# A change to a kernel

A Trainium2 kernel in Tile for eight cores. Each change is traced through the code before it is run; then its result is given, and at the end why.

## The inputs

From the reference program:

~~~python
D_MODEL = 1024
BATCH = 1
SEQ = 256
DEPTH = 2
HEAD_DIM = 64
MLA_HEADS = 6
MLA_NOPE = 64
MLA_ROPE = 32
MLA_V = 64
MLA_Q_RANK = 256
MLA_KV_RANK = 128
ROPE_THETA = 10000.0
MLA_Q_BLOCK = 128
MOBA_HEADS = 6
MOBA_BLOCK = 256
MOBA_TOPK = 3
MOBA_Q_CHUNK = 32
DIL_PATTERNS = ((128, 1), (512, 4), (2048, 16))
DIL_GROUP_HEADS = 4
DIL_HEADS = DIL_GROUP_HEADS * len(DIL_PATTERNS)
N_ALIBI = DIL_HEADS + MOBA_HEADS
N_BRANCHES = 3
D_FF = 2816
NORM_EPS = 1e-6
NEG_INF = -1e30
MLA_IN = MLA_Q_RANK + MLA_KV_RANK + MLA_ROPE
MOBA_IN = 3 * MOBA_HEADS * HEAD_DIM
DIL_IN = 3 * DIL_HEADS * HEAD_DIM
GATE_IN = N_BRANCHES * D_MODEL
IN_COLS = MLA_IN + MOBA_IN + DIL_IN + GATE_IN
MLA_OUT = MLA_HEADS * MLA_V
MOBA_OUT = MOBA_HEADS * HEAD_DIM
DIL_OUT = DIL_GROUP_HEADS * HEAD_DIM
kernel_name = 'hybrid_mla_moba_dilated_block'
_drawn_inputs = setup_float32
def setup_float32(seed: int = 0) -> dict:
    key = jax.random.key(0)
    ks = jax.random.split(key, 20)
    def nrm(k, shape, fan_in):
        return jax.random.normal(k, shape, jnp.float32) * (fan_in ** -0.5)
    def gain(k, shape):
        return 1.0 + 0.01 * jax.random.normal(k, shape, jnp.float32)
    return {
        'x': jax.random.normal(ks[0], (BATCH, SEQ, D_MODEL), jnp.float32),
        'ffn1_norm': gain(ks[1], (DEPTH, D_MODEL)),
        'ffn1_w_gate': nrm(ks[2], (DEPTH, D_MODEL, D_FF), D_MODEL),
        'ffn1_w_up': nrm(ks[3], (DEPTH, D_MODEL, D_FF), D_MODEL),
        'ffn1_w_down': nrm(ks[4], (DEPTH, D_FF, D_MODEL), D_FF),
        'mix_norm': gain(ks[5], (DEPTH, D_MODEL)),
        'w_in': nrm(ks[6], (DEPTH, D_MODEL, IN_COLS), D_MODEL),
        'q_norm': gain(ks[7], (DEPTH, MLA_Q_RANK)),
        'w_uq': nrm(ks[8], (DEPTH, MLA_Q_RANK, MLA_HEADS * (MLA_NOPE + MLA_ROPE)), MLA_Q_RANK),
        'kv_norm': gain(ks[9], (DEPTH, MLA_KV_RANK)),
        'w_ukv': nrm(ks[10], (DEPTH, MLA_KV_RANK, MLA_HEADS * (MLA_NOPE + MLA_V)), MLA_KV_RANK),
        'w_br_mla': nrm(ks[11], (DEPTH, MLA_OUT, D_MODEL), MLA_OUT),
        'w_br_moba': nrm(ks[12], (DEPTH, MOBA_OUT, D_MODEL), MOBA_OUT),
        'w_br_dil': nrm(ks[13], (DEPTH, DIL_OUT, D_MODEL), DIL_OUT),
        'w_out': nrm(ks[14], (DEPTH, D_MODEL, D_MODEL), D_MODEL),
        'ffn2_norm': gain(ks[15], (DEPTH, D_MODEL)),
        'ffn2_w_gate': nrm(ks[16], (DEPTH, D_MODEL, D_FF), D_MODEL),
        'ffn2_w_up': nrm(ks[17], (DEPTH, D_MODEL, D_FF), D_MODEL),
        'ffn2_w_down': nrm(ks[18], (DEPTH, D_FF, D_MODEL), D_FF),
        'final_norm': gain(ks[19], (D_MODEL,)),
    }
def setup_float32(seed=0):
    import zlib
    import numpy as np
    out = dict(_drawn_inputs(seed))
    spreads = {}
    factors = {'ffn1_norm': 8.0,
     'mix_norm': 8.0,
     'q_norm': 8.0,
     'kv_norm': 8.0,
     'ffn2_norm': 8.0,
     'final_norm': 5.682}
    for name, (base, spread) in spreads.items():
        noise = np.random.default_rng([zlib.crc32(name.encode()), seed]).standard_normal(out[name].shape)
        drawn = base * np.exp(spread * noise) if base else spread * noise
        out[name] = jnp.asarray(drawn.astype(out[name].dtype))
    for name, factor in factors.items():
        out[name] = (out[name] * factor).astype(out[name].dtype)
    return out
def setup_inputs():
    return {k: jnp.asarray(v).astype(jnp.bfloat16) for k, v in setup_float32(0).items()}
~~~

## The kernel

This version passes the check below. Parts that the changes do not touch are left out, as marked.

~~~python
import numpy as np
import ml_dtypes
import concourse.bass as bass
from concourse import mybir
F32 = mybir.dt.float32
F16 = mybir.dt.float16
BF = mybir.dt.bfloat16
I32 = mybir.dt.int32
A = mybir.AluOpType
AF = mybir.ActivationFunctionType
AX = mybir.AxisListType.X
NCORE = 8
GROUPS = [list(range(8))]
T = 128
STREAMS = (0, 1)
ALL8 = ("core_a", "core_b", "hbm")
EPS = 1e-6
ENGINES = {mybir.EngineType.PE, mybir.EngineType.Activation, mybir.EngineType.DVE, mybir.EngineType.Pool}
NEG = -1e30
def input_shard_spec():
    col = (None, None, ALL8)
    return {
        "ffn1_w_gate": col, "ffn1_w_up": col, "ffn1_w_down": col,
        "ffn2_w_gate": col, "ffn2_w_up": col, "ffn2_w_down": col,
        "w_br_mla": col, "w_br_moba": col, "w_br_dil": col, "w_out": col,
    }
class Cols:
    def __init__(self):
        self.n = 0
        self.at = {}
    def add(self, name, width):
        self.at[name] = (self.n, self.n + width)
        self.n += width
def _tables():
    bf = ml_dtypes.bfloat16
    slopes = (2.0 ** (-8.0 * np.arange(1, 19, dtype=np.float32) / 18)).astype(np.float32)
    pos = np.arange(256)
    dist = (pos[:, None] - pos[None, :]).astype(np.float32)
    cb = Cols()
    for n, w in (("iq", 384), ("ik2", 192), ("ik3", 64), ("ikr", 96), ("ikrr", 96), ("iv1", 192), ("iv4", 192), ("oq", 1), ("ok", 1),
                 ("bh0", 384), ("bl0", 384), ("bh1", 768), ("bl1", 768)):
        cb.add(n, w)
    cf = Cols()
    for n, w in (("fm", 1), ("epsz", 2), ("qs", 1), ("pen", 9), ("flag", 9), ("one", 8), ("rope", 1024)):
        cf.add(n, w)
    tb = np.zeros((8, 128, cb.n), np.float32)
    tf = np.zeros((8, 128, cf.n), np.float32)
    offs = np.zeros((8, 16), np.int32)
    inv = 10000.0 ** (-np.arange(0, 32, 2, dtype=np.float32) / 32)
    ang = pos[:, None].astype(np.float32) * inv[None, :]
    cos, sin = np.cos(ang).T.astype(np.float32), np.sin(ang).T.astype(np.float32)
    cos, sin = np.concatenate([cos, cos]), np.concatenate([sin, sin])
    for r in range(8):
        B = lambda n: tb[r][:, cb.at[n][0]:cb.at[n][1]]
        Fl = lambda n: tf[r][:, cf.at[n][0]:cf.at[n][1]]
        mla = r in (4, 5)
        for u in range(3):
            ok = dist >= 0
            if mla:
                b = np.where(ok, 0.0, NEG)
            else:
                if r < 4:
                    s = slopes[u * 4 + r]
                    ok = [ok & (dist <= 128), ok & (dist % 4 == 0), ok & (dist % 16 == 0)][u]
                else:
                    s = slopes[12 + 3 * (r - 6) + u]
                b = np.where(ok, -s * dist, NEG)
            b = b.astype(np.float32)
            hi = b.astype(bf).astype(np.float32)
            lo = np.where(b > -1e29, b - hi, 0.0)
            B("bh0")[:, u * 128:(u + 1) * 128] = hi[:128, :128]
            B("bl0")[:, u * 128:(u + 1) * 128] = lo[:128, :128]
            B("bh1")[:, u * 256:(u + 1) * 256] = hi[128:]
            B("bl1")[:, u * 256:(u + 1) * 256] = lo[128:]
        i64 = np.arange(64)
        i16 = np.arange(16)
        if not mla:
            iq = B("iq").reshape(128, 2, 3, 64)
# ... lines 79 to 127 left out
        if mla:
            offs[r, :7] = [0, step, 256, 192, 448, 288 * (r - 4), 384 * (r - 4)]
        else:
            offs[r, :7] = [q[0], step, k[0], v[2], v[0], 0, 0]
    return tb.astype(bf), tf, offs, cb.at, cf.at
def kernel(tc, ins, outs):
    nc = tc.nc
    tb_np, tf_np, offs_np, CB, CF = _tables()
    tb_d = nc.inline_tensor(tb_np, name="tabb")
    tf_d = nc.inline_tensor(tf_np, name="tabf")
    offs_d = nc.inline_tensor(offs_np, name="taboff")
    id_np = np.eye(128, dtype=np.float32)
# ... lines 140 to 142 left out
    with ExitStack() as es:
        cpool = es.enter_context(tc.sbuf_pool(name="const", bufs=1))
        wpool = es.enter_context(tc.sbuf_pool(name="w", bufs=1))
        rpool = es.enter_context(tc.sbuf_pool(name="recv", bufs=1))
        work = es.enter_context(tc.sbuf_pool(name="work", bufs=2))
        pp = es.enter_context(tc.psum_pool(name="ps", bufs=7))
        es.enter_context(tc.manual_schedule(engines=ENGINES))
        def psum(name):
            return pp.tile([128, 512], F32, name=name, tag="b")
        wbank = es.enter_context(tc.psum_pool(name="psw", bufs=1)).tile([128, 512], F32, name="wbank")
        ot_off = cpool.tile([1, 16], I32, name="ot")
        pid_a = nc.scalar.partition_id()
        nc.scalar.dma_start(out=ot_off[:], in_=offs_d[bass.ds(pid_a, 1), :])
        xo_in = cpool.tile([128, 2, 128], BF, name="xo_in")
# ... lines 157 to 160 left out
        def wdma(out, in_, us):
            i = nc.sync.dma_start(out=out, in_=in_)
            ins_ = i.ins
            if pace[0]:
                tot = 0.0
                for prev, c in reversed(chain):
                    tot += c
                    if tot >= 2.2:
                        tc.add_manual_dep(ins_, prev.name,
                                          mybir.DependencyInfo(mybir.DependencyClass.Sync, mybir.DependencyReason.DATA),
                                          reason="pace")
                        break
            chain.append((ins_, us))
            return i
        idb = cpool.tile([128, 128], BF, name="idb")
        idh = cpool.tile([128, 128], F16, name="idh")
        nrm1 = cpool.tile([16, 128], BF, name="nrm1")
        nrm = cpool.tile([46, 128], BF, name="nrm")
        tb = cpool.tile([128, tb_np.shape[2]], BF, name="tb")
        tf = cpool.tile([128, tf_np.shape[2]], F32, name="tf")
        xin = [work.tile([128, 1024], BF, name=f"xin{s}", tag="out_t") for s in STREAMS]
# ... lines 182 to 184 left out
        rows = {"ffn1_norm": 0}
# ... lines 186 to 193 left out
        def load_rest():
            for v in ("mix_norm", "ffn2_norm", "final_norm", "q_norm", "kv_norm"):
                src = ins[v].rearrange("(c f) -> c f", f=128) if v == "final_norm" else ins[v].rearrange("l (c f) -> (l c) f", f=128)
                k = src.shape[0]
                nc.sync.dma_start(out=nrm[rows[v] - 16:rows[v] - 16 + k, :], in_=src)
            pid = nc.sync.partition_id()
            wdma(tf[:], tf_d[bass.ds(pid, 1)].rearrange("o p f -> (o p) f"), 1.6)
            nc.sync.dma_start(out=xo_in[:], in_=x3[:, :, bass.ds(pid * 128, 128)])
            for c0, c1 in ((0, CB["bh0"][0]), (CB["bh0"][0], CB["bh1"][0]), (CB["bh1"][0], tb_np.shape[2])):
                wdma(tb[:, c0:c1], tb_d[bass.ds(pid, 1)].rearrange("o p f -> (o p) f")[:, c0:c1], (c1 - c0) / 1400)
            pace[0] = True
        W = [dict(), dict()]
        def load_ffn(l, f):
            wg = wpool.tile([128, 8, 352], BF, name="wg", tag="wg", bufs=3)
            wu = wpool.tile([128, 8, 352], BF, name="wu", tag="wu", bufs=3)
            wda = wpool.tile([128, 8, 2, 128], BF, name="wda", tag="wda", bufs=3)
            wdb = wpool.tile([96, 8, 128], BF, name="wdb", tag="wdb", bufs=3)
            g = ins[f"{f}_w_gate"][l].rearrange("(c p) d -> p c d", p=128)
            u = ins[f"{f}_w_up"][l].rearrange("(c p) d -> p c d", p=128)
            for c in range(0, 8, 4):
                wdma(wg[:, c:c + 4, :], g[:, c:c + 4, :], 1.1)
            if l == 0 and f == "ffn1":
                nc.sync.dma_start(out=idh[:], in_=idh_d[:, :])
            for c in range(0, 8, 4):
                wdma(wu[:, c:c + 4, :], u[:, c:c + 4, :], 1.1)
            if l == 0 and f == "ffn1":
                nc.sync.dma_start(out=xin[1][:], in_=x3[:, 1, :])
            d = ins[f"{f}_w_down"][l].rearrange("(r j) d -> r j d", r=8)
            for r in range(0, 8, 4):
                wdma(wda[:, r:r + 4], d[r:r + 4, :256].rearrange("r (p c) d -> p r c d", c=2), 0.8)
            wdma(wdb[:], d[:, 256:].rearrange("r p d -> p r d"), 1.1)
            if l == 0 and f == "ffn1":
                load_rest()
            W[l][f] = (wg, wu, wda, wdb)
        def tbs(n):
            return tb[:, CB[n][0]:CB[n][1]]
        def tfs(n, p0=0, p1=128):
            return tf[p0:p1, CF[n][0]:CF[n][1]]
        offs = []
        def load_tables():
            his = (1760, 256, 2528, 3808, 3296, 288, 384)
            v = [nc.sync.value_load(ot_off[0:1, i:i + 1], min_val=0, max_val=h) for i, h in enumerate(his)]
            q0, step, k0, v2, v0, uq, kv = v
            offs.extend([q0, q0 + step, q0 + step * 2, v2, k0, k0 + step, k0 + step * 2, v0, v0 + step, uq, kv])
        def load_mix(l):
            w = {}
            wuq = wpool.tile([128, 2, 288], BF, name="wuq", tag="wuq", bufs=2)
            wdma(wuq[:], ins["w_uq"][l].rearrange("(c p) d -> p c d", p=128)[:, :, bass.ds(offs[9], 288)], 0.43)
            wkv = wpool.tile([128, 3, 128], BF, name="wkv", tag="wkv", bufs=2)
            wdma(wkv[:].rearrange("p u e -> p (u e)"), ins["w_ukv"][l][:, bass.ds(offs[10], 384)], 0.3)
            w1 = wpool.tile([128, 8, 9, 64], BF, name="w1", tag="w1", bufs=2)
# ... lines 245 to 248 left out
            wgt = wpool.tile([128, 3, 8, 128], BF, name="wgt", tag="wgt", bufs=2)
            for b in range(3):
                wdma(wgt[:, b], wi[:, :, bass.ds(pid * 128 + (3872 + b * 1024), 128)], 1.46)
            bra = wpool.tile([128, 8, 128], BF, name="bra", tag="bra", bufs=2)
            brb = wpool.tile([64, 8, 128], BF, name="brb", tag="brb", bufs=2)
# ... lines 254 to 261 left out
            wo = wpool.tile([128, 8, 128], BF, name="wo", tag="wo", bufs=2)
# ... lines 263 to 265 left out
        def build_mix(l):
            w = W[l]["mix"]
            wuq, wkv = w["wuq"], w["wkv"]
            mq = wpool.tile([128, 2, 3, 64], F16, name="mq", tag="mq", bufs=2)
            mqr = wpool.tile([128, 2, 3, 32], F16, name="mqr", tag="mqr", bufs=2)
            mqrr = wpool.tile([128, 2, 3, 32], F16, name="mqrr", tag="mqrr", bufs=2)
            mk2 = wpool.tile([128, 3, 64], F16, name="mk2", tag="mk2", bufs=2)
            mv2 = wpool.tile([128, 3, 64], F16, name="mv2", tag="mv2", bufs=2)
            G = wpool.tile([128, 3], F32, name="G", tag="G", bufs=2)
            r = rows["q_norm"] + 2 * l
            nc.vector.tensor_scalar(G[:, 0:2], gT[:, r:r + 2], tfs("fm"), None, op0=A.mult)
            r = rows["kv_norm"] + l
            nc.vector.tensor_scalar(G[:, 2:3], gT[:, r:r + 1], tfs("fm"), None, op0=A.mult)
            iq = tbs("iq").rearrange("p (c u e) -> p c u e", c=2, u=3)
            for c in range(2):
                wq = wuq[:, c, :].rearrange("p (u e) -> p u e", u=3)
                nc.vector.scalar_tensor_tensor(mq[:, c], wq[:, :, 0:64], G[:, c:c + 1], iq[:, c], op0=A.mult, op1=A.add)
                nc.vector.tensor_scalar(mqr[:, c], wq[:, :, 64:96], G[:, c:c + 1], None, op0=A.mult)
            nc.vector.scalar_tensor_tensor(mk2[:], wkv[:, :, 0:64], G[:, 2:3],
                                           tbs("ik2").rearrange("p (u e) -> p u e", u=3), op0=A.mult, op1=A.add)
            nc.vector.tensor_scalar(mv2[:], wkv[:, :, 64:128], G[:, 2:3], None, op0=A.mult)
            m6 = mqr[:].rearrange("p c u e -> p (c u) e")
            r6 = mqrr[:].rearrange("p c u e -> p (c u) e")
            nc.vector.tensor_scalar(r6[:, :, 0:16], m6[:, :, 16:32], -1.0, None, op0=A.mult)
            nc.vector.tensor_copy(r6[:, :, 16:32], m6[:, :, 0:16])
            w.update(mq=mq, mqr=mqr, mqrr=mqrr, mk2=mk2, mv2=mv2)
        onesb = cpool.tile([128, 128], BF, name="onesb")
        nc.vector.memset(onesb[:], 1.0)
        onesh = cpool.tile([128, 128], F16, name="onesh")
        nc.vector.memset(onesh[:], 1.0)
        ones8 = cpool.tile([8, 1], F32, name="ones8")
        nc.vector.memset(ones8[:], 1.0 / 1024)
        eps8 = cpool.tile([128, 1], F32, name="eps8")
        nc.vector.memset(eps8[:], EPS / 8)
        mhalf = cpool.tile([128, 2], F32, name="mhalf")
        nc.vector.memset(mhalf[:], -0.5)
        id8 = cpool.tile([128, 128], F16, name="id8")
        id2 = cpool.tile([128, 128], F16, name="id2")
        xr = [[rpool.tile([128, 8, T], F16, name=f"xr{s}{i}") for i in range(2)] for s in STREAMS]
        sr = [[rpool.tile([128, 8], F32, name=f"sr{s}{i}") for i in range(2)] for s in STREAMS]
        hra = [rpool.tile([128, 8, 2, T], F16, name=f"hra{s}") for s in STREAMS]
        hrb = [rpool.tile([96, 8, T], F16, name=f"hrb{s}") for s in STREAMS]
        ara = [rpool.tile([128, 8, T], F16, name=f"ara{s}") for s in STREAMS]
        arb = [rpool.tile([64, 8, T], F16, name=f"arb{s}") for s in STREAMS]
        mr = [rpool.tile([128, 8, T], F16, name=f"mr{s}") for s in STREAMS]
        allr = [t[:] for s in STREAMS for t in (*xr[s], *sr[s], hra[s], hrb[s], ara[s], arb[s], mr[s])]
        xhi = [cpool.tile([128, T], F16, name=f"xhi{s}") for s in STREAMS]
        xlo = [cpool.tile([128, T], F16, name=f"xlo{s}") for s in STREAMS]
        KN = cpool.tile([64, 3, 256], F16, name="KN")
        KR = cpool.tile([96, 256], F16, name="KR")
        V = cpool.tile([128, 2, 192], F16, name="V")
        load_ffn(0, "ffn1")
        gps = pp.tile([128, 64], BF, name="gps", tag="b")
        gT = cpool.tile([128, 62], F32, name="gT")
        gown = cpool.tile([128, 7], F32, name="gown")
# ... lines 321 to 327 left out
        sem_i = [0]
        def bcast(dst, src, rep):
            sem = cc.sems[sem_i[0]]
            sem_i[0] += 1
            inc = cc.remote_dma_broadcast_einops(dst, src, remote_sem=sem, repeat=rep)
            cc.wait_inc(sem, inc, acquire=[dst])
        def keep_warm(n):
            for _ in range(n):
                nc.tensor.matmul(wbank[:, :128], lhsT=onesb[:], rhs=idb[:], start=True, stop=True)
        X = [None, None]
        R = [None, None]
        rcol = [None, None]
        def rstd_col(v, eps, k, name):
            r = work.tile([128, k], F32, name=f"rc{name}", tag=f"rc{name}", bufs=4)
            if eps is None:
                nc.vector.tensor_reduce(r[:], v, axis=AX, op=A.add)
            else:
                nc.vector.tensor_scalar(r[:], v, eps, None, op0=A.add)
            nc.gpsimd.tensor_tensor(r[:], r[:], mhalf[:, :k], op=A.pow)
            return r
        def stats_mm(s):
            pass
        def stats_col(s):
            rcol[s] = rstd_col(ST[s][:], None, 1, f"x{s}")
        def stats_spread(s):
            dg = work.tile([128, 128], F16, name="dgr", tag="dgr", bufs=3)
            nc.vector.tensor_scalar(dg[:], idh[:], rcol[s][:], None, op0=A.mult)
            o = psum("sp")
            nc.tensor.matmul(o[:, :T], lhsT=onesh[:], rhs=dg[:], start=True, stop=True)
            R[s] = work.tile([128, T], F32, name="R", tag="R", bufs=4)
            nc.scalar.copy(R[s][:], o[:, :T])
        QRs = [cpool.tile([96, 3, T], F16, name=f"QR{s}") for s in STREAMS]
        for s in STREAMS:
            nc.vector.memset(QRs[s][:], 0.0)
        ST = [None, None]
        xcount = [0, 0]
        def init_x(s):
            if s == 0:
                nc.tensor.transpose(gps[:, 0:16], nrm1[:], idb[:16, :16])
                nc.vector.tensor_copy(gT[:, 0:16], gps[:, 0:16])
            xg = xr[s][1]
            for hlf in range(2):
                xt = pp.tile([128, 4, T], BF, name="xt", tag="b")
                for c in range(4):
                    nc.tensor.transpose(xt[:, c, :], xin[s][:, (hlf * 4 + c) * 128:(hlf * 4 + c + 1) * 128], idb[:])
                if hlf == 0:
                    nc.vector.tensor_tensor(xg[:, 0:4, :], xt[:], gT[:, 0:4].unsqueeze(2).to_broadcast([128, 4, T]), op=A.mult)
                else:
                    for c in range(4):
                        nc.scalar.activation(xg[:, 4 + c, :], xt[:, c, :], AF.Copy, scale=gT[:, 4 + c:5 + c])
            X[s] = xg
        def init_stats(s):
            sqx = work.tile([128, 1024], BF, name="sqx", tag="sqx", bufs=1)
            ssc = work.tile([128, 1], F32, name="ssc", tag="ssc")
            nc.scalar.activation(sqx[:], xin[s][:], AF.Square, scale=1.0 / 32, accum_out=ssc[:])
            rcol[s] = rstd_col(ssc[:], EPS, 1, f"x{s}")
        def init_rest():
            nc.vector.tensor_scalar(id8[:], idh[:], 0.125, None, op0=A.mult)
            nc.vector.tensor_scalar(id2[:], idh[:], 2.0, None, op0=A.mult)
            for s in STREAMS:
                xp = pp.tile([128, T], BF, name="xp", tag="b")
# ... lines 389 to 391 left out
            gp2 = pp.tile([128, 64], BF, name="gp2", tag="b")
            nc.tensor.transpose(gp2[:, :46], nrm[:], idb[:46, :46])
            nc.vector.tensor_copy(gT[:, 16:62], gp2[:, :46])
            gsel = cpool.tile([128, 7, 8], F32, name="gsel")
# ... lines 396 to 398 left out
        def update_x(s, y, coef, grow):
            xs = work.tile([128, T], F16, name="xs", tag="xs", bufs=4)
            nc.vector.tensor_scalar(xs[:], y[:], gown[:, grow:grow + 1], coef, op0=A.mult, op1=A.mult)
            sq = work.tile([128, T], BF, name="sqo", tag="sqo", bufs=4)
            nc.scalar.activation(sq[:], y[:], AF.Square, scale=coef)
            i = xcount[s] % 2
            xcount[s] += 1
            bcast(xr[s][i][:], xs[:], "R p f -> S p R f")
            keep_warm(10)
            pst = psum("pst")
            nc.tensor.matmul(pst[:, 0:1], lhsT=sq[:], rhs=onesb[:, 0:1], start=True, stop=True)
            st = work.tile([128, 1], F32, name="st", tag="st", bufs=4)
            nc.scalar.activation(st[:], pst[:, 0:1], AF.Identity, bias=eps8[:], scale=1.0 / 1024)
            bcast(sr[s][i][:].unsqueeze(2), st[:], "R p f -> S p R f")
            X[s] = xr[s][i]
            ST[s] = sr[s][i]
            nc.scalar.activation(xhi[s][:], y[:], AF.Copy, scale=coef)
            nc.vector.scalar_tensor_tensor(xlo[s][:], y[:], coef, xhi[s][:], op0=A.mult, op1=A.subtract)
        def seed_y(s, ident):
            y = psum("y")[:, :T]
            nc.tensor.matmul(y[:], lhsT=ident[:], rhs=xhi[s][:], start=True, stop=False)
            nc.tensor.matmul(y[:], lhsT=ident[:], rhs=xlo[s][:], start=False, stop=False)
            return y
        U = [None, None]
        def up_gate(l, f, s, first=False):
            wg, wu, wda, wdb = W[l][f]
            x = X[s]
            pa, pu, pu2 = psum("pa"), psum("pu"), psum("pu2")
            def chunk(w, p, c, o):
                lh = w[:, :, 0:256].rearrange("p k (j c) -> p k c j", c=2)[:, :, c, :] if c < 2 else w[:, :, 256:352]
                for k in range(8):
                    nc.tensor.matmul(p[:128 if c < 2 else 96, o * T:(o + 1) * T], lhsT=lh[:, k, :], rhs=x[:, k, :],
                                     start=k == 0, stop=k == 7)
            chunk(wg, pa, 0, 0)
            if not first:
                stats_mm(s)
                stats_col(s)
            chunk(wg, pa, 1, 1)
            chunk(wg, pa, 2, 2)
            stats_spread(s)
            U[s] = (chunk, wu, pa, pu, pu2)
        def up_up(s):
            chunk, wu, pa, pu, pu2 = U[s]
            chunk(wu, pu, 0, 0)
            chunk(wu, pu, 1, 1)
            chunk(wu, pu2, 2, 0)
        def up_act(s):
            chunk, wu, pa, pu, pu2 = U[s]
            G = []
            for grp in range(2):
                nch, P, c0 = (2, 128, 0) if grp == 0 else (1, 96, 2)
                Rb = R[s][:P].unsqueeze(1).to_broadcast([P, nch, T])
                sh = [P, nch, T]
                av = work.tile(sh, F32, name="av", tag=f"av{grp}")
                th = work.tile(sh, F32, name="th", tag=f"th{grp}")
                ar = work.tile(sh, F32, name="ar", tag=f"ar{grp}")
                nc.vector.tensor_tensor(av[:], pa[:P, c0 * T:(c0 + nch) * T].rearrange("p (c t) -> p c t", c=nch), Rb, op=A.mult)
                nc.scalar.activation(th[:], av[:], AF.Tanh, scale=0.5)
                G.append((nch, P, Rb, av, th, ar))
            for grp in range(2):
                nch, P, Rb, av, th, ar = G[grp]
                nc.vector.tensor_tensor(ar[:], av[:], Rb, op=A.mult)
            U[s] = U[s] + (G,)
        def up_h(s):
            chunk, wu, pa, pu, pu2, G = U[s]
            for grp in range(2):
                nch, P, Rb, av, th, ar = G[grp]
                h = work.tile([P, nch, T], F16, name="h", tag=f"h{grp}")
                nc.vector.scalar_tensor_tensor(ar[:], th[:], 1.0, ar[:], op0=A.add, op1=A.mult)
                p = (pu if grp == 0 else pu2)[:P, :nch * T].rearrange("p (c t) -> p c t", c=nch)
                nc.vector.scalar_tensor_tensor(h[:], p, 1.0 / 32, ar[:], op0=A.mult, op1=A.mult)
                if grp == 0:
                    bcast(hra[s][:], h[:], "R p c f -> S p R c f")
                else:
                    bcast(hrb[s][:], h[:, 0, :], "R p f -> S p R f")
        def ffn_down(l, f, s, grow):
            wg, wu, wda, wdb = W[l][f]
            y = seed_y(s, id8)
            for c in range(2):
                for r in range(8):
                    nc.tensor.matmul(y[:], lhsT=wda[:, r, c, :], rhs=hra[s][:, r, c, :], start=False, stop=False)
            for r in range(8):
                nc.tensor.matmul(y[:], lhsT=wdb[:, r, :], rhs=hrb[s][:, r, :], start=False, stop=r == 7)
            update_x(s, y, 8.0, grow)
        st_ = [dict(), dict()]
        def mix_a(l, s):
            w = W[l]["mix"]
            x = X[s]
            w1 = w["w1"]
            za, zb = psum("za"), psum("zb")
            def chunk(c, b0):
                o = za[:, c * T:(c + 1) * T] if c < 3 else zb[:, (c - 3) * T:(c - 2) * T]
                for k in range(8):
                    nc.tensor.matmul(o, lhsT=w1[:, k, b0:b0 + 2, :].rearrange("p b e -> p (b e)"), rhs=x[:, k, :],
                                     start=k == 0, stop=k == 7)
            chunk(0, 0)
            stats_mm(s)
            stats_col(s)
            chunk(1, 2)
            chunk(2, 4)
            stats_spread(s)
            yield
            chunk(3, 6)
            chunk(4, 7)
            z = work.tile([128, 5, T], F16, name="z")
            nc.vector.tensor_tensor(z[:, 0:3, :], za[:, :3 * T].rearrange("p (c t) -> p c t", c=3),
                                    R[s][:].unsqueeze(1).to_broadcast([128, 3, T]), op=A.mult)
            sq = work.tile([128, 3, T], BF, name="zsq")
            nc.scalar.activation(sq[:], z[:, 0:3, :], AF.Square)
            nc.vector.tensor_tensor(z[:, 3:5, :], zb[:, :2 * T].rearrange("p (c t) -> p c t", c=2),
                                    R[s][:].unsqueeze(1).to_broadcast([128, 2, T]), op=A.mult)
            st_[s].update(z=z, sq=sq)
        def mix_c(l, s):
# ... lines 512 to 518 left out
            QN = work.tile([64, 3, T], F16, name="QN")
            nc.scalar.activation(QN[:].rearrange("p u t -> p (u t)"), q[:64, :3 * T], AF.Copy, scale=tfs("qs", 0, 64))
# ... lines 521 to 531 left out
            nc.tensor.matmul(vv[:, 193:194], lhsT=sq[:, 2, :], rhs=tbs("ok"), start=True, stop=True)
            rr = work.tile([128, 2], F32, name="rr", tag="rr", bufs=4)
            nc.vector.tensor_tensor(rr[:], vv[:, 192:194], tfs("epsz"), op=A.add)
            nc.gpsimd.tensor_tensor(rr[:], rr[:], mhalf[:], op=A.pow)
            for u in range(3):
                o = kk[:64, u * T:(u + 1) * T]
                nc.tensor.matmul(o, lhsT=w["mk2"][:, u, :], rhs=z[:, 2, :], start=True, stop=u < 2)
                if u == 2:
                    nc.tensor.matmul(o, lhsT=tbs("ik3")[:64], rhs=z[:64, 3, :], start=False, stop=True)
            rt = work.tile([96, 4, T], F16, name="ropet", tag="ropet", bufs=2)
            QR = QRs[s]
            nc.vector.tensor_tensor(rt[:].rearrange("p a t -> p (a t)"), qr[:96, :], tfs("rope", 0, 96)[:, s * 512:(s + 1) * 512], op=A.mult)
            for u in range(3):
                pu = slice(u * 32, u * 32 + 32)
                nc.vector.tensor_tensor(QR[pu, u, :], rt[pu, 0, :], rt[pu, 1, :], op=A.add)
            nc.vector.tensor_tensor(KR[:, ts], rt[:, 2, :], rt[:, 3, :], op=A.add)
            dk = work.tile([128, 128], F16, name="dk", tag="dgr", bufs=3)
            nc.vector.tensor_scalar(dk[:], idh[:], rr[:, 1:2], None, op0=A.mult)
            yield
            nc.tensor.matmul(kk[:64, 3 * T:4 * T], lhsT=onesh[:, :64], rhs=dk[:], start=True, stop=True)
            rks = work.tile([64, T], F32, name="rks", tag="rks")
            nc.scalar.copy(rks[:], kk[:64, 3 * T:4 * T])
            nc.vector.tensor_tensor(KN[:, :, ts], kk[:64, :3 * T].rearrange("p (u t) -> p u t", u=3),
                                    rks[:].unsqueeze(1).to_broadcast([64, 3, T]), op=A.mult)
            nc.scalar.activation(V[:, s, :], vv[:, :192], AF.Copy, scale=rr[:, 1:2])
            st_[s].update(QN=QN, QR=QR, rr=rr)
        def mix_gates(l, s):
            w = W[l]["mix"]
            pg = psum("pg")
            for b in range(3):
                for k in range(8):
                    nc.tensor.matmul(pg[:, b * T:(b + 1) * T], lhsT=w["wgt"][:, b, k, :], rhs=X[s][:, k, :], start=k == 0, stop=k == 7)
                yield
            gv = work.tile([128, 3, T], F32, name="gv", tag="gv")
            nc.vector.tensor_tensor(gv[:], pg[:, :3 * T].rearrange("p (c t) -> p c t", c=3),
                                    R[s][:].unsqueeze(1).to_broadcast([128, 3, T]), op=A.mult)
            nc.scalar.activation(gv[:], gv[:], AF.Tanh, scale=0.5)
            st_[s]["g"] = gv
        def mix_scores(l, s):
            Wd = T * (s + 1)
            QN, QR, rr = st_[s]["QN"], st_[s]["QR"], st_[s]["rr"]
            bh = tbs(f"bh{s}").rearrange("p (u k) -> p u k", u=3)
            bl = tbs(f"bl{s}").rearrange("p (u k) -> p u k", u=3)
            sc = [psum("sc0")] + ([psum("sc1")] if s else [])
            n0 = 2 if s else 3
            m = work.tile([128, 3], F32, name="m")
            def sl(u):
                return sc[u // n0][:, (u % n0) * Wd:(u % n0) * Wd + Wd]
            for u in range(3):
                nc.tensor.matmul(sl(u), lhsT=idb[:], rhs=bh[:, u, :], start=True, stop=False)
                nc.tensor.matmul(sl(u), lhsT=idb[:], rhs=bl[:, u, :], start=False, stop=False)
                nc.tensor.matmul(sl(u), lhsT=QR[:, u, :], rhs=KR[:, :Wd], start=False, stop=False)
                nc.tensor.matmul(sl(u), lhsT=QN[:, u, :], rhs=KN[:, u, :Wd], start=False, stop=True)
            nc.vector.tensor_reduce(m[:, 0:n0], sc[0][:, :n0 * Wd].rearrange("p (u k) -> p u k", u=n0), axis=AX, op=A.max)
            if s:
                nc.vector.tensor_reduce(m[:, 2:3], sc[1][:, :Wd].rearrange("p (u k) -> p u k", u=1), axis=AX, op=A.max)
            mm = work.tile([128, 3, 3], F32, name="mm")
            nc.vector.tensor_tensor(mm[:], m[:].unsqueeze(1).to_broadcast([128, 3, 3]),
                                    tfs("pen").rearrange("p (u v) -> p u v", u=3), op=A.add)
            nm = work.tile([128, 3], F32, name="nm")
            nc.vector.tensor_reduce(nm[:], mm[:], axis=AX, op=A.max, negate=True)
            nc.vector.tensor_scalar(nm[:], nm[:], rr[:, 0:1], None, op0=A.mult)
            p = work.tile([128, 3, 256], F16, name="p")
            den = work.tile([128, 3], F32, name="den")
            for u in range(3):
                nc.scalar.activation(p[:, u, :Wd], sl(u), AF.Exp, bias=nm[:, u:u + 1], scale=rr[:, 0:1], accum_out=den[:, u:u + 1])
            yield
            dd = work.tile([128, 3, 3], F32, name="dd")
            nc.vector.tensor_tensor(dd[:], den[:].unsqueeze(1).to_broadcast([128, 3, 3]),
                                    tfs("flag").rearrange("p (u v) -> p u v", u=3), op=A.mult)
            D = work.tile([128, 3], F32, name="D")
            nc.vector.tensor_reduce(D[:], dd[:], axis=AX, op=A.add)
            nc.vector.reciprocal(D[:], D[:])
            dg = work.tile([128, 3, 128], F16, name="dg")
            for u in range(3):
                nc.vector.tensor_scalar(dg[:, u, :], idh[:], D[:, u:u + 1], None, op0=A.mult)
            st_[s].update(p=p, dg=dg)
        def mix_pv(l, s):
            nb = s + 1
            p, dg = st_[s]["p"], st_[s]["dg"]
            pT = work.tile([128, 2, 3, T], F16, name="pT")
# ... lines 613 to 626 left out
            oa = work.tile([128, T], F16, name="oa")
            ob = work.tile([64, T], F16, name="ob")
# ... lines 629 to 632 left out
        def mix_br(l, s):
            w = W[l]["mix"]
            br, br2 = psum("br"), psum("br2")
            g = st_[s]["g"]
            t = work.tile([128, 3, T], F32, name="brt", tag="brt")
            mg = work.tile([128, T], F16, name="mg")
            for b, cores in ((0, (4, 5)), (1, (6, 7)), (2, (0, 1, 2, 3))):
                o = br[:, b * T:(b + 1) * T] if b < 2 else br2[:, :T]
                for i, r in enumerate(cores):
                    nc.tensor.matmul(o, lhsT=w["bra"][:, r, :], rhs=ara[s][:, r, :], start=i == 0, stop=False)
                for i, r in enumerate(cores):
                    nc.tensor.matmul(o, lhsT=w["brb"][:, r, :], rhs=arb[s][:, r, :], start=False, stop=i == len(cores) - 1)
            nc.vector.scalar_tensor_tensor(t[:, 0:2, :], g[:, 0:2, :], 1.0, br[:, :2 * T].rearrange("p (b t) -> p b t", b=2), op0=A.add, op1=A.mult)
            nc.vector.tensor_tensor(t[:, 0, :], t[:, 0, :], t[:, 1, :], op=A.add)
            nc.vector.scalar_tensor_tensor(t[:, 2, :], g[:, 2, :], 1.0, br2[:, :T], op0=A.add, op1=A.mult)
            nc.vector.tensor_tensor(mg[:], t[:, 0, :], t[:, 2, :], op=A.add)
            bcast(mr[s][:], mg[:], "R p f -> S p R f")
        def mix_out(l, s, grow):
            w = W[l]["mix"]
            y = seed_y(s, id2)
            for r in range(8):
                nc.tensor.matmul(y[:], lhsT=w["wo"][:, r, :], rhs=mr[s][:, r, :], start=False, stop=r == 7)
            update_x(s, y, 0.5, grow)
        def run(g):
            for _ in g:
                pass
        def ffn(l, f, grow, first=False, mid=None, late=None):
            up_gate(l, f, 0, first)
            up_up(0)
            if first:
                init_x(1)
            up_act(0)
            if first:
                init_stats(1)
            up_gate(l, f, 1, first)
            up_h(0)
            up_up(1)
            up_act(1)
            up_h(1)
            if mid:
                mid()
            ffn_down(l, f, 0, grow)
            ffn_down(l, f, 1, grow)
            if late:
                late()
        init_x(0)
        init_stats(0)
        for l in range(2):
            ffn(l, "ffn1", rows["mix_norm", l], first=l == 0, mid=init_rest if l == 0 else None,
                late=None)
            a0, a1 = mix_a(l, 0), mix_a(l, 1)
            g0, g1 = mix_gates(l, 0), mix_gates(l, 1)
            d0, d1 = mix_scores(l, 0), mix_scores(l, 1)
            e0, e1 = mix_pv(l, 0), mix_pv(l, 1)
            c0, c1 = mix_c(l, 0), mix_c(l, 1)
            def steps(g, n):
                for _ in range(n):
                    next(g)
            run(a0)
            next(a1)
            if l == 0:
                build_mix(0)
# ... lines 695 to 698 left out
            next(d0)
            next(c1)
            steps(g1, 2)
            run(c1)
            run(d0)
            next(e0)
            next(d1)
            run(e0)
            steps(g1, 1)
            run(g0)
            run(g1)
            keep_warm(24)
            run(d1)
            run(e1)
            mix_br(l, 0)
            keep_warm(12)
            mix_br(l, 1)
            for s in STREAMS:
                mix_out(l, s, rows["ffn2_norm", l])
            ffn(l, "ffn2", rows["ffn1_norm", 1] if l == 0 else rows["final"], mid=(lambda: build_mix(1)) if l == 0 else None)
        for s in STREAMS:
            stats_mm(s)
            stats_col(s)
            rs = rcol[s]
            ot = work.tile([128, 1024], BF, name="out_t", tag="out_t")
            for hlf in range(2):
                xt = pp.tile([128, 512], F16, name="xtf", tag="b")
# ... lines 726 to 733 left out
~~~

## The check

Each version is built for the chip and then run in the instruction-level simulator with its race detector on. The run must end, and the outputs must be finite and agree with the reference within bounds. A version can fail by a data race, a semaphore race, a deadlock, NaN or inf, wrong values, a read of memory that it has not written, or a refusal by the build. The simulator fills memory that was never written with NaN and refuses most reads of bytes that still belong to an earlier tile. Tile gives a tile its slot at its first write; tiles of one tag take their slots in the order in which the code first writes them, while other ready work may be reordered; a deadlock over slots is found when the kernel is built. The race detector takes semaphore waits and drains, with what follows from them, as order. Queue order serves between TensorE's matmuls and transposes, except in the row-tile case below; on another engine it does not order a compute instruction's write after an earlier compute instruction's read, whatever the distance. It also counts as data races, when nothing orders them, two engines on one PSUM bank and 32-partition quadrant, reads included; two matmuls from different row tiles of one tiling mode into one bank and quadrant; and two Pool instructions in which different Q7 cores both read or both write the same 16 partitions, the cores being counted from each operand's start partition. A wait on an engine's compute instruction covers its earlier compute instructions. Most reads of SBUF or PSUM bytes last written under another tensor's name are refused, padding included.

## Change 1, to the kernel above

~~~diff
--- before.py
+++ after.py
@@ -38,7 +38,7 @@
     dist = (pos[:, None] - pos[None, :]).astype(np.float32)
     cb = Cols()
     for n, w in (("iq", 384), ("ik2", 192), ("ik3", 64), ("ikr", 96), ("ikrr", 96), ("iv1", 192), ("iv4", 192), ("oq", 1), ("ok", 1),
-                 ("bh0", 384), ("bl0", 384), ("bh1", 768), ("bl1", 768)):
+                 ("mk0", 384), ("mk1", 768)):
         cb.add(n, w)
     cf = Cols()
     for n, w in (("fm", 1), ("epsz", 2), ("qs", 1), ("pen", 9), ("flag", 9), ("one", 8), ("rope", 1024)):
@@ -46,6 +46,7 @@
     tb = np.zeros((8, 128, cb.n), np.float32)
     tf = np.zeros((8, 128, cf.n), np.float32)
     offs = np.zeros((8, 16), np.int32)
+    ax = np.zeros((8, 4, 4, 384), np.float16)
     inv = 10000.0 ** (-np.arange(0, 32, 2, dtype=np.float32) / 32)
     ang = pos[:, None].astype(np.float32) * inv[None, :]
     cos, sin = np.cos(ang).T.astype(np.float32), np.sin(ang).T.astype(np.float32)
@@ -56,22 +57,27 @@
         mla = r in (4, 5)
         for u in range(3):
             ok = dist >= 0
-            if mla:
-                b = np.where(ok, 0.0, NEG)
-            else:
-                if r < 4:
-                    s = slopes[u * 4 + r]
-                    ok = [ok & (dist <= 128), ok & (dist % 4 == 0), ok & (dist % 16 == 0)][u]
-                else:
-                    s = slopes[12 + 3 * (r - 6) + u]
-                b = np.where(ok, -s * dist, NEG)
-            b = b.astype(np.float32)
-            hi = b.astype(bf).astype(np.float32)
-            lo = np.where(b > -1e29, b - hi, 0.0)
-            B("bh0")[:, u * 128:(u + 1) * 128] = hi[:128, :128]
-            B("bl0")[:, u * 128:(u + 1) * 128] = lo[:128, :128]
-            B("bh1")[:, u * 256:(u + 1) * 256] = hi[128:]
-            B("bl1")[:, u * 256:(u + 1) * 256] = lo[128:]
+            s = np.float32(0)
+            if r < 4:
+                s = slopes[u * 4 + r]
+                ok = [ok & (dist <= 128), ok & (dist % 4 == 0), ok & (dist % 16 == 0)][u]
+            elif not mla:
+                s = slopes[12 + 3 * (r - 6) + u]
+            mk = np.where(ok, 0.0, NEG)
+            B("mk0")[:, u * 128:(u + 1) * 128] = mk[:128, :128]
+            B("mk1")[:, u * 256:(u + 1) * 256] = mk[128:]
+            sh = np.float16(s)
+            sl = np.float16(s - np.float32(sh))
+            qc = slice(u * 128, (u + 1) * 128)
+            kc = slice(u * 256, (u + 1) * 256)
+            ka = ax[r].reshape(4, 2, 768)[:, 1]
+            for st in range(2):
+                ax[r, :2, st, qc] = pos[st * 128:(st + 1) * 128]
+                ax[r, 2, st, qc] = sh
+                ax[r, 3, st, qc] = sl
+            ka[0, kc] = -sh
+            ka[1, kc] = -sl
+            ka[2:, kc] = pos
         i64 = np.arange(64)
         i16 = np.arange(16)
         if not mla:
@@ -129,10 +135,11 @@
             offs[r, :7] = [0, step, 256, 192, 448, 288 * (r - 4), 384 * (r - 4)]
         else:
             offs[r, :7] = [q[0], step, k[0], v[2], v[0], 0, 0]
-    return tb.astype(bf), tf, offs, cb.at, cf.at
+    return tb.astype(bf), tf, offs, ax, cb.at, cf.at
 def kernel(tc, ins, outs):
     nc = tc.nc
-    tb_np, tf_np, offs_np, CB, CF = _tables()
+    tb_np, tf_np, offs_np, ax_np, CB, CF = _tables()
+    ax_d = nc.inline_tensor(ax_np, name="tabax")
     tb_d = nc.inline_tensor(tb_np, name="tabb")
     tf_d = nc.inline_tensor(tf_np, name="tabf")
     offs_d = nc.inline_tensor(offs_np, name="taboff")
@@ -172,6 +179,8 @@
                         break
             chain.append((ins_, us))
             return i
+        KT = cpool.tile([100, 3, 256], F16, name="KT")
+        QK = [cpool.tile([100, 3, T], F16, name=f"QK{s}") for s in STREAMS]
         idb = cpool.tile([128, 128], BF, name="idb")
         idh = cpool.tile([128, 128], F16, name="idh")
         nrm1 = cpool.tile([16, 128], BF, name="nrm1")
@@ -199,8 +208,11 @@
             pid = nc.sync.partition_id()
             wdma(tf[:], tf_d[bass.ds(pid, 1)].rearrange("o p f -> (o p) f"), 1.6)
             nc.sync.dma_start(out=xo_in[:], in_=x3[:, :, bass.ds(pid * 128, 128)])
-            for c0, c1 in ((0, CB["bh0"][0]), (CB["bh0"][0], CB["bh1"][0]), (CB["bh1"][0], tb_np.shape[2])):
+            for c0, c1 in ((0, CB["mk0"][0]), (CB["mk0"][0], tb_np.shape[2])):
                 wdma(tb[:, c0:c1], tb_d[bass.ds(pid, 1)].rearrange("o p f -> (o p) f")[:, c0:c1], (c1 - c0) / 1400)
+            for st in STREAMS:
+                nc.sync.dma_start(out=QK[st][96:100].rearrange("p u t -> p (u t)"), in_=ax_d[bass.ds(pid, 1), :, st, :].rearrange("o p f -> (o p) f"))
+            nc.sync.dma_start(out=KT[96:100].rearrange("p u t -> p (u t)"), in_=ax_d[bass.ds(pid, 1), :, 2:4, :].rearrange("o p a f -> (o p) (a f)"))
             pace[0] = True
         W = [dict(), dict()]
         def load_ffn(l, f):
@@ -311,8 +323,6 @@
         allr = [t[:] for s in STREAMS for t in (*xr[s], *sr[s], hra[s], hrb[s], ara[s], arb[s], mr[s])]
         xhi = [cpool.tile([128, T], F16, name=f"xhi{s}") for s in STREAMS]
         xlo = [cpool.tile([128, T], F16, name=f"xlo{s}") for s in STREAMS]
-        KN = cpool.tile([64, 3, 256], F16, name="KN")
-        KR = cpool.tile([96, 256], F16, name="KR")
         V = cpool.tile([128, 2, 192], F16, name="V")
         load_ffn(0, "ffn1")
         gps = pp.tile([128, 64], BF, name="gps", tag="b")
@@ -356,9 +366,6 @@
             nc.tensor.matmul(o[:, :T], lhsT=onesh[:], rhs=dg[:], start=True, stop=True)
             R[s] = work.tile([128, T], F32, name="R", tag="R", bufs=4)
             nc.scalar.copy(R[s][:], o[:, :T])
-        QRs = [cpool.tile([96, 3, T], F16, name=f"QR{s}") for s in STREAMS]
-        for s in STREAMS:
-            nc.vector.memset(QRs[s][:], 0.0)
         ST = [None, None]
         xcount = [0, 0]
         def init_x(s):
@@ -404,16 +411,22 @@
             i = xcount[s] % 2
             xcount[s] += 1
             bcast(xr[s][i][:], xs[:], "R p f -> S p R f")
-            keep_warm(10)
-            pst = psum("pst")
-            nc.tensor.matmul(pst[:, 0:1], lhsT=sq[:], rhs=onesb[:, 0:1], start=True, stop=True)
-            st = work.tile([128, 1], F32, name="st", tag="st", bufs=4)
-            nc.scalar.activation(st[:], pst[:, 0:1], AF.Identity, bias=eps8[:], scale=1.0 / 1024)
-            bcast(sr[s][i][:].unsqueeze(2), st[:], "R p f -> S p R f")
             X[s] = xr[s][i]
             ST[s] = sr[s][i]
-            nc.scalar.activation(xhi[s][:], y[:], AF.Copy, scale=coef)
-            nc.vector.scalar_tensor_tensor(xlo[s][:], y[:], coef, xhi[s][:], op0=A.mult, op1=A.subtract)
+            def rest():
+                pst = psum("pst")
+                nc.tensor.matmul(pst[:, 0:1], lhsT=sq[:], rhs=onesb[:, 0:1], start=True, stop=True)
+                st = work.tile([128, 1], F32, name="st", tag="st", bufs=4)
+                nc.scalar.activation(st[:], pst[:, 0:1], AF.Identity, bias=eps8[:], scale=1.0 / 1024)
+                bcast(sr[s][i][:].unsqueeze(2), st[:], "R p f -> S p R f")
+                nc.scalar.activation(xhi[s][:], y[:], AF.Copy, scale=coef)
+                nc.vector.scalar_tensor_tensor(xlo[s][:], y[:], coef, xhi[s][:], op0=A.mult, op1=A.subtract)
+            pend[s] = rest
+        pend = [None, None]
+        def flush(s):
+            if pend[s]:
+                pend[s]()
+                pend[s] = None
         def seed_y(s, ident):
             y = psum("y")[:, :T]
             nc.tensor.matmul(y[:], lhsT=ident[:], rhs=xhi[s][:], start=True, stop=False)
@@ -430,6 +443,7 @@
                     nc.tensor.matmul(p[:128 if c < 2 else 96, o * T:(o + 1) * T], lhsT=lh[:, k, :], rhs=x[:, k, :],
                                      start=k == 0, stop=k == 7)
             chunk(wg, pa, 0, 0)
+            flush(1 - s)
             if not first:
                 stats_mm(s)
                 stats_col(s)
@@ -475,6 +489,8 @@
             wg, wu, wda, wdb = W[l][f]
             y = seed_y(s, id8)
             for c in range(2):
+                if c == 1:
+                    flush(1 - s)
                 for r in range(8):
                     nc.tensor.matmul(y[:], lhsT=wda[:, r, c, :], rhs=hra[s][:, r, c, :], start=False, stop=False)
             for r in range(8):
@@ -492,6 +508,7 @@
                     nc.tensor.matmul(o, lhsT=w1[:, k, b0:b0 + 2, :].rearrange("p b e -> p (b e)"), rhs=x[:, k, :],
                                      start=k == 0, stop=k == 7)
             chunk(0, 0)
+            flush(1 - s)
             stats_mm(s)
             stats_col(s)
             chunk(1, 2)
@@ -516,8 +533,7 @@
             for u in range(3):
                 for c in range(2):
                     nc.tensor.matmul(q[:64, u * T:(u + 1) * T], lhsT=w["mq"][:, c, u, :], rhs=z[:, c, :], start=c == 0, stop=c == 1)
-            QN = work.tile([64, 3, T], F16, name="QN")
-            nc.scalar.activation(QN[:].rearrange("p u t -> p (u t)"), q[:64, :3 * T], AF.Copy, scale=tfs("qs", 0, 64))
+            nc.scalar.activation(QK[s][0:64].rearrange("p u t -> p (u t)"), q[:64, :3 * T], AF.Copy, scale=tfs("qs", 0, 64))
             for i, m in enumerate((w["mqr"], w["mqrr"])):
                 for c in range(2):
                     nc.tensor.matmul(qr[:96, i * T:(i + 1) * T], lhsT=m[:, c].rearrange("p u e -> p (u e)"), rhs=z[:, c, :],
@@ -539,22 +555,22 @@
                 if u == 2:
                     nc.tensor.matmul(o, lhsT=tbs("ik3")[:64], rhs=z[:64, 3, :], start=False, stop=True)
             rt = work.tile([96, 4, T], F16, name="ropet", tag="ropet", bufs=2)
-            QR = QRs[s]
             nc.vector.tensor_tensor(rt[:].rearrange("p a t -> p (a t)"), qr[:96, :], tfs("rope", 0, 96)[:, s * 512:(s + 1) * 512], op=A.mult)
             for u in range(3):
                 pu = slice(u * 32, u * 32 + 32)
-                nc.vector.tensor_tensor(QR[pu, u, :], rt[pu, 0, :], rt[pu, 1, :], op=A.add)
-            nc.vector.tensor_tensor(KR[:, ts], rt[:, 2, :], rt[:, 3, :], op=A.add)
+                nc.vector.tensor_tensor(QK[s][64:96, u, :], rt[pu, 0, :], rt[pu, 1, :], op=A.add)
+            nc.vector.tensor_tensor(KT[64:96, :, ts], rt[64:96, 2, :].unsqueeze(1).to_broadcast([32, 3, T]),
+                                    rt[64:96, 3, :].unsqueeze(1).to_broadcast([32, 3, T]), op=A.add)
+            yield
             dk = work.tile([128, 128], F16, name="dk", tag="dgr", bufs=3)
             nc.vector.tensor_scalar(dk[:], idh[:], rr[:, 1:2], None, op0=A.mult)
-            yield
             nc.tensor.matmul(kk[:64, 3 * T:4 * T], lhsT=onesh[:, :64], rhs=dk[:], start=True, stop=True)
             rks = work.tile([64, T], F32, name="rks", tag="rks")
             nc.scalar.copy(rks[:], kk[:64, 3 * T:4 * T])
-            nc.vector.tensor_tensor(KN[:, :, ts], kk[:64, :3 * T].rearrange("p (u t) -> p u t", u=3),
+            nc.vector.tensor_tensor(KT[0:64, :, ts], kk[:64, :3 * T].rearrange("p (u t) -> p u t", u=3),
                                     rks[:].unsqueeze(1).to_broadcast([64, 3, T]), op=A.mult)
             nc.scalar.activation(V[:, s, :], vv[:, :192], AF.Copy, scale=rr[:, 1:2])
-            st_[s].update(QN=QN, QR=QR, rr=rr)
+            st_[s].update(rr=rr)
         def mix_gates(l, s):
             w = W[l]["mix"]
             pg = psum("pg")
@@ -569,19 +585,16 @@
             st_[s]["g"] = gv
         def mix_scores(l, s):
             Wd = T * (s + 1)
-            QN, QR, rr = st_[s]["QN"], st_[s]["QR"], st_[s]["rr"]
-            bh = tbs(f"bh{s}").rearrange("p (u k) -> p u k", u=3)
-            bl = tbs(f"bl{s}").rearrange("p (u k) -> p u k", u=3)
+            rr = st_[s]["rr"]
+            mk = tbs(f"mk{s}").rearrange("p (u k) -> p u k", u=3)
             sc = [psum("sc0")] + ([psum("sc1")] if s else [])
             n0 = 2 if s else 3
             m = work.tile([128, 3], F32, name="m")
             def sl(u):
                 return sc[u // n0][:, (u % n0) * Wd:(u % n0) * Wd + Wd]
             for u in range(3):
-                nc.tensor.matmul(sl(u), lhsT=idb[:], rhs=bh[:, u, :], start=True, stop=False)
-                nc.tensor.matmul(sl(u), lhsT=idb[:], rhs=bl[:, u, :], start=False, stop=False)
-                nc.tensor.matmul(sl(u), lhsT=QR[:, u, :], rhs=KR[:, :Wd], start=False, stop=False)
-                nc.tensor.matmul(sl(u), lhsT=QN[:, u, :], rhs=KN[:, u, :Wd], start=False, stop=True)
+                nc.tensor.matmul(sl(u), lhsT=idb[:], rhs=mk[:, u, :], start=True, stop=False)
+                nc.tensor.matmul(sl(u), lhsT=QK[s][:, u, :], rhs=KT[:, u, :Wd], start=False, stop=True)
             nc.vector.tensor_reduce(m[:, 0:n0], sc[0][:, :n0 * Wd].rearrange("p (u k) -> p u k", u=n0), axis=AX, op=A.max)
             if s:
                 nc.vector.tensor_reduce(m[:, 2:3], sc[1][:, :Wd].rearrange("p (u k) -> p u k", u=1), axis=AX, op=A.max)
@@ -642,6 +655,7 @@
                     nc.tensor.matmul(o, lhsT=w["bra"][:, r, :], rhs=ara[s][:, r, :], start=i == 0, stop=False)
                 for i, r in enumerate(cores):
                     nc.tensor.matmul(o, lhsT=w["brb"][:, r, :], rhs=arb[s][:, r, :], start=False, stop=i == len(cores) - 1)
+            yield
             nc.vector.scalar_tensor_tensor(t[:, 0:2, :], g[:, 0:2, :], 1.0, br[:, :2 * T].rearrange("p (b t) -> p b t", b=2), op0=A.add, op1=A.mult)
             nc.vector.tensor_tensor(t[:, 0, :], t[:, 0, :], t[:, 1, :], op=A.add)
             nc.vector.scalar_tensor_tensor(t[:, 2, :], g[:, 2, :], 1.0, br2[:, :T], op0=A.add, op1=A.mult)
@@ -653,12 +667,18 @@
             for r in range(8):
                 nc.tensor.matmul(y[:], lhsT=w["wo"][:, r, :], rhs=mr[s][:, r, :], start=False, stop=r == 7)
             update_x(s, y, 0.5, grow)
+            if s == 0:
+                keep_warm(8)
+                flush(0)
         def run(g):
             for _ in g:
                 pass
-        def ffn(l, f, grow, first=False, mid=None, late=None):
+        def ffn(l, f, grow, first=False, mid=None, inner=None):
             up_gate(l, f, 0, first)
+            if inner:
+                inner()
             up_up(0)
+            flush(1)
             if first:
                 init_x(1)
             up_act(0)
@@ -673,13 +693,10 @@
                 mid()
             ffn_down(l, f, 0, grow)
             ffn_down(l, f, 1, grow)
-            if late:
-                late()
         init_x(0)
         init_stats(0)
         for l in range(2):
-            ffn(l, "ffn1", rows["mix_norm", l], first=l == 0, mid=init_rest if l == 0 else None,
-                late=None)
+            ffn(l, "ffn1", rows["mix_norm", l], first=l == 0, mid=init_rest if l == 0 else None)
             a0, a1 = mix_a(l, 0), mix_a(l, 1)
             g0, g1 = mix_gates(l, 0), mix_gates(l, 1)
             d0, d1 = mix_scores(l, 0), mix_scores(l, 1)
@@ -688,6 +705,7 @@
             def steps(g, n):
                 for _ in range(n):
                     next(g)
+            b0, b1 = mix_br(l, 0), mix_br(l, 1)
             run(a0)
             next(a1)
             if l == 0:
@@ -698,25 +716,27 @@
             steps(g0, 3)
             next(d0)
             next(c1)
-            steps(g1, 2)
-            run(c1)
+            steps(g1, 1)
             run(d0)
             next(e0)
+            run(c1)
             next(d1)
             run(e0)
-            steps(g1, 1)
+            steps(g1, 2)
             run(g0)
             run(g1)
-            keep_warm(24)
+            next(b0)
             run(d1)
+            next(e1)
+            run(b0)
             run(e1)
-            mix_br(l, 0)
-            keep_warm(12)
-            mix_br(l, 1)
-            for s in STREAMS:
-                mix_out(l, s, rows["ffn2_norm", l])
-            ffn(l, "ffn2", rows["ffn1_norm", 1] if l == 0 else rows["final"], mid=(lambda: build_mix(1)) if l == 0 else None)
+            keep_warm(8)
+            mix_out(l, 0, rows["ffn2_norm", l])
+            run(b1)
+            ffn(l, "ffn2", rows["ffn1_norm", 1] if l == 0 else rows["final"], mid=(lambda: build_mix(1)) if l == 0 else None,
+                inner=lambda: mix_out(l, 1, rows["ffn2_norm", l]))
         for s in STREAMS:
+            flush(1 - s)
             stats_mm(s)
             stats_col(s)
             rs = rcol[s]
~~~

### Trace

1. The diff, in order.
 - `_tables`: `bh0/bl0/bh1/bl1` (2304 columns) become `mk0/mk1` (1152). A new fp16 table `ax` of [8,4,4,384] is returned and placed as `tabax`.
 - `KT` [100,3,256] and `QK[s]` [100,3,128], fp16 in `cpool`, replace `KN`, `KR`, `QRs` and the work tile `QN`.
 - `load_rest`: two table DMAs for `tb` instead of three, and three DMAs into rows 96:100 of `QK[0]`, `QK[1]`, `KT`.
 - `update_x`: the `st`/`sr`/`xhi`/`xlo` half becomes the closure `rest`, run by `flush`; `keep_warm(10)` goes. Flush calls are added in `up_gate`, `ffn_down`, `mix_a`, `mix_out`, `ffn` and the tail.
 - `mix_c`: writes go to `QK`/`KT`, and the yield moves ahead of `dk`.
 - `mix_scores`: two matmuls per u instead of four.
 - `mix_br` becomes a generator; `mix_out(l, 1)` moves into `ffn2` as `inner`; the mix schedule is permuted.

2. Table arithmetic. `ax[r].reshape(4, 2, 768)[:, 1]` on a contiguous [4,4,384] is a view, so assignments to `ka` land in slots 2 and 3. Rows 0 and 1 of Q hold pos_q against `-sh`, `-sl`. Rows 2 and 3 hold `sh`, `sl` against pos_k. The product is -(sh+sl)(q-k), the old `-s * dist`. Is fp16 enough? Positions up to 255 are exact. The smallest slope is 2^-8, its residue at most about 2^-20, representable to 2^-25 or so, giving an error near 1e-5 after multiplying by 255. Were residues flushed, the loss would still be about 2.4e-4. Sums are fp32 in PSUM, so cancellation of values below 190 costs little. MLA cores have s = 0 and mask only. The bias still enters before `scale=rr[:, 0:1]`, as it did through `bh`/`bl`. Values agree.

3. DMA shapes. `ax_d[bass.ds(pid, 1), :, st, :]` is [1,4,384], viewed as [4,384]; the target `QK[st][96:100]` flattened is [4,384]. For `KT`, [1,4,2,384] becomes [4,768], with `a` and `f` contiguous, against [4,3·256]. Both sides are fp16, so no cast is asked of an SP queue. The partition stays in dim 0. `QK` and `KT` are created before `load_ffn(0, "ffn1")` calls `load_rest`.

4. Are all 100 contraction rows written before the first read? `QK[s]`: rows 0:64 by the scalar `activation`, 64:96 by three adds for u = 0, 1, 2, 96:100 by DMA. `KT` columns 0:128: rows 0:64 by the `rks` multiply, 64:96 by the broadcast add, 96:100 by DMA. For s = 0 the matmul reads `KT[:, u, :128]`, for s = 1 all 256 columns. `next(d0)` requires c0 finished beforehand, in partly hidden lines, but `rr = st_[s]["rr"]` already needed that in the old order. `next(d1)` follows `run(c1)`. No NaN row remains.

5. Rope meaning. Formerly `QR` was block diagonal in 96 rows against `KR[:, :Wd]` over 96 rows, so the passing code required the three 32-row groups of `KR` to hold the same rotated key. Taking rows 64:96 for all u is therefore equivalent for MLA. On other cores, `mqr` is multiplied by `fm`; the value of `fm` lies in the left-out table lines, but the old product used the same query rows, and if `fm` is 0 there, these rows are zero whatever the key group. Lines 79 to 127 are not printed, and this inference is the only dependence on them.

6. Operand legality. `QK[s][64:96, u, :]` takes two SBUF inputs both starting at 32u, the same quadrant, with output starting at 64. The Trainium skill's rule on VectorE concerns two SBUF inputs starting in different quadrants; here they agree. `KT[64:96]` takes both inputs from partition 64, step-0 broadcast of [32,3,128]. `KT[0:64]` takes one PSUM input. The matmul has K = 100 from partition 0, M = 128, N at most 256. Each `sl(u)` stays in one 2 KiB bank: s = 0 gives 384 columns in sc0, s = 1 gives 512 and 256.

7. Accumulation. Inside sc0 each u opens with `start=True` on `mk` and closes on `QK` before the next u starts. The skill's PSUM page says `first_mm` clears bits, not data, so closed neighbours keep their sums. The flushed `pst` matmul inside `ffn_down` falls between matmuls of the open `y`; does it clear the bits of `y`? It is a separate PSUM tile, padded to its own bank. Harmless.

8. Is every `flush(s)` ahead of `stats_col(s)` and `seed_y(s)`?
 - l=0 ffn1: nothing pending until `ffn_down(0)` sets pend[0]; `ffn_down(1)` at c == 1 runs rest(0), then sets pend[1].
 - `run(a0)`: `flush(1)` runs rest(1); `stats_col(0)` reads `sr` from rest(0). `next(a1)` finds both done.
 - `mix_out(0)`: seeds from rest(0), then flushes itself. ffn2 `up_gate(0)` is served. `inner` seeds stream 1 from rest(1) and sets pend[1]; `flush(1)` after `up_up(0)` precedes `up_gate(1)`.
 - ffn2 down repeats the first pattern, and l=1 `up_gate(0)` flushes stream 1. The tail calls `flush(1)` before `stats_col(0)`; the second trip needs nothing.
 `rest` captures its own `i`, `y`, `sq`, `coef` per call. Each pending closure is run before another replaces it.

9. Generator counts. `g1`: 1 + 2 steps reach its third yield, then `run` finishes; the old order was 2 + 1. `run(g0)` and `run(g1)` precede `next(b0)`, which reads `st_[0]["g"]`. `b0` reads `ara[0]` after `run(e0)`; `b1` starts after `run(e1)`. Gates use X[s] before `mix_out` changes it. `next(e1)` needs one yield in `mix_pv`, which `next(e0)` already presumes.

10. Could PSUM run out of its seven slots? Entering mix: y1, za0, pst is 3. At `next(c1)`: pg0 and q, qr, kk, vv make 5, with `qr` and `q` finished at the yield. Then pg0, pg1, kk1, vv1 are live when `next(e0)` runs. That is 4 plus whatever the hidden first half of `mix_pv(0)` holds; three spares remain, with one 128-key block to transpose. `run(c1)` releases two before sc0, sc1. After the gates finish, `next(b0)` holds br, br2 while `next(e1)` adds its own. The worst of ffn2 is pa, y1, pu, pu2, pst, making 5. Only the hidden count leaves doubt.

11. Work tags. `R`, `st`, `sqo`, `xs`, `rr` have 4 slots with at most two outstanding per stream. `dgr` has 3, and `dk` now sits beside its readers. `z` of stream 1 is consumed by c1 before the next layer. `p`, `dg`, `brt`, `mg`, `gv` have one tile per stream.

12. Remote buffers. Broadcast order changes identically on all cores, and the total stays the same, so `cc.sems` (hidden) needs no more entries. Can a peer overwrite `sr[s][i]` before it is read? Reuse is two updates later, and the sender first needs this core's intermediate h or mg, which depends on R and hence on that `sr`. For `mr`, `ara` and `hra`, the next write likewise follows a later x broadcast from the reader. Correction on `xr[1]` with the moved `mix_out(1)`: the gates of stream 1 still precede `b1`, whose mg feeds that update, so this also holds.

13. Same-tile writes by ACT, DVE and DMA into `QK` are partition-disjoint. Layer 1 overwrites follow PE reads through Tile's dependencies. Space shrinks: `tb` alone loses 2304 bytes per partition.

14. Weighing: no printed line yields a certain fault. The riskiest new access is the 100-row read of `QK`/`KT`, closed by the DMAs to `[96:100]` and the writes to 0:64 and 64:96 ahead of `next(d0)`. Second is the PSUM count around `next(e0)`, which appears to fit. The forecast is a pass.

Verdict before the run: it passes the check (chance of passing: 82 in 100).

### Result

The version passed the check.

## Why change 1 passed

A near version read memory that it had not written, or went out of bounds:

~~~text
concourse.bass_interp.WorkerFailure: Worker process crashed during simulation: 1 (exit code 1), 2 (exit code 1), 3 (exit code 1), 4 (exit code 1), 5 (exit code 1), 6 (exit code 1), 7 (exit code 1), 8 (exit code 1)
Worker 1 raised RuntimeError: Attempt to read data for sbuf tensor sr11_154 (id: 33) accessed memory that's uninitialized
(The other workers' errors are in this exception's `raised`, and on stderr.)
~~~

From that version to this one:

~~~diff
--- before.py
+++ after.py
@@ -679,4 +679,5 @@
                 inner()
             up_up(0)
+            flush(1)
             if first:
                 init_x(1)
~~~

It holds because every deferred `rest` runs before its statistics are read. The tightest place is stream 1 in the first `ffn2`. `up_gate` for stream 0 calls `flush(1 - s)` before `inner` runs `mix_out(l, 1, ...)`, so it cannot run the closure that this `mix_out` then stores in `pend[1]`. `update_x` has already set `ST[s] = sr[s][i]`, though nothing has sent to that buffer. `up_gate` for stream 1 flushes only stream 0, then `stats_col(1)` reduces `ST[1][:]`. The added `flush(1)` after `up_up(0)` is the one call between them that runs the closure.

The near version lacks exactly that line. The buffer it names, `sr11`, is `sr[1][1]`: stream 1's first update (`ffn1`) uses i = 0, the `mix_out` update i = 1. So the read came before that buffer's first broadcast was even issued; the next `flush(1)` stood in `ffn_down`.

Rule, from the code and the settled facts: `cc.wait_inc` with `acquire=[dst]` makes this core's later reads and writes of `dst` wait for the count, not its earlier ones, so a read written before the broadcast is not protected by it. The message supplies the refusal of uninitialized bytes.

The trace in hindsight. The forecast was right. Step 8 decided it: "`flush(1)` after `up_up(0)` precedes `up_gate(1)`". Step 14 ranked `QK`/`KT` and the PSUM count as riskiest and omitted the flush order that the near version broke.

Step 2 is false in "Were residues flushed, the loss would still be about 2.4e-4": it took only slopes near 2^-8. Any residue below 2^-14 is subnormal in fp16, so the bound is 255·2^-14, about 1.6e-2. The pass shows only that the outputs stayed within the bounds, not whether any residue was flushed.

Step 5 rested on left-out table lines, step 4 on the hidden schedule lines before `next(d0)`, step 10 on hidden `mix_c` and `mix_pv` lines, step 12 on hidden `cc.sems`. The pass settles these doubts for the build and the simulator; chip behaviour was not run.

To carry over. When the second half of an update is deferred into a closure while its result buffer is published at once, check for each stream that a flush stands between storing the closure and the first read of that buffer, especially where a call has moved past an existing flush.
